# A change to a kernel

A Trainium2 kernel in raw Bass. Each change is traced through the code before it is run; then its result is given, and at the end why.

## The inputs

From the reference program:

~~~python
D_MODEL = 1024
BATCH = 1
SEQ = 256
DEPTH = 1
HEAD_DIM = 64
DIFF_WIDTH = D_MODEL // 2
DIFF_V_DIM = 2 * HEAD_DIM
N_DIFF_HEADS = DIFF_WIDTH // DIFF_V_DIM
MOBA_WIDTH = D_MODEL - DIFF_WIDTH
N_MOBA_HEADS = MOBA_WIDTH // HEAD_DIM
MIX_WIDTH = DIFF_WIDTH + MOBA_WIDTH
DQ_COLS = N_DIFF_HEADS * 2 * HEAD_DIM
DK_COLS = N_DIFF_HEADS * 2 * HEAD_DIM
DV_COLS = N_DIFF_HEADS * DIFF_V_DIM
MQ_COLS = N_MOBA_HEADS * HEAD_DIM
MK_COLS = N_MOBA_HEADS * HEAD_DIM
MV_COLS = N_MOBA_HEADS * HEAD_DIM
IN_WIDTH = DQ_COLS + DK_COLS + DV_COLS + MQ_COLS + MK_COLS + MV_COLS
Q_BLOCK = 128
MOBA_Q_BLOCK = 64
MOBA_BLOCK = 256
MOBA_TOPK = 3
N_BUCKETS = 32
MAX_DISTANCE = 128
N_BIAS_HEADS = N_DIFF_HEADS + N_MOBA_HEADS
N_GROUPS = 4
EXPERTS_PER_GROUP = 8
N_EXPERTS = N_GROUPS * EXPERTS_PER_GROUP
EXPERT_TOPK = 2
EXPERT_FF = D_MODEL // 2
EPS = 1e-6
NEG = -1e30
kernel_name = "hymba_diff_moba_hmoe_block"
_drawn_inputs = setup_inputs
def setup_inputs(seed: int = 0) -> dict:
    key = jax.random.key(seed)
    ks = jax.random.split(key, 24)
    f32 = jnp.float32
    nrm = lambda k, shape, s: jax.random.normal(k, shape, f32) * s
    gain = lambda k, shape: 1.0 + 0.05 * jax.random.normal(k, shape, f32)
    d = D_MODEL
    return {
        "x": nrm(ks[0], (BATCH, SEQ, d), 1.0),
        "c": nrm(ks[1], (BATCH, d), 1.0),
        "w_ada": nrm(ks[2], (DEPTH, d, 6 * d), 0.5 * d ** -0.5),
        "b_ada": nrm(ks[3], (DEPTH, 6 * d), 0.01),
        "pre_mix_gain": gain(ks[4], (DEPTH, d)),
        "post_mix_gain": gain(ks[5], (DEPTH, d)),
        "pre_ffn_gain": gain(ks[6], (DEPTH, d)),
        "post_ffn_gain": gain(ks[7], (DEPTH, d)),
        "w_in": nrm(ks[8], (DEPTH, d, IN_WIDTH), d ** -0.5),
        "lambda_q1": nrm(ks[9], (DEPTH, HEAD_DIM), 0.1),
        "lambda_k1": nrm(ks[10], (DEPTH, HEAD_DIM), 0.1),
        "lambda_q2": nrm(ks[11], (DEPTH, HEAD_DIM), 0.1),
        "lambda_k2": nrm(ks[12], (DEPTH, HEAD_DIM), 0.1),
        "diff_head_gain": gain(ks[13], (DEPTH, DIFF_V_DIM)),
        "w_out": nrm(ks[14], (DEPTH, MIX_WIDTH, d), MIX_WIDTH ** -0.5),
        "rel_bias": nrm(ks[15], (N_BUCKETS, N_BIAS_HEADS), 0.5),
        "w_group": nrm(ks[16], (DEPTH, d, N_GROUPS), d ** -0.5),
        "b_group": nrm(ks[17], (DEPTH, N_GROUPS), 0.01),
        "w_expert": nrm(ks[18], (DEPTH, d, N_EXPERTS), d ** -0.5),
        "b_expert": nrm(ks[19], (DEPTH, N_EXPERTS), 0.01),
        "w_gate": nrm(ks[20], (DEPTH, N_EXPERTS, d, EXPERT_FF), d ** -0.5),
        "w_up": nrm(ks[21], (DEPTH, N_EXPERTS, d, EXPERT_FF), d ** -0.5),
        "w_down": nrm(ks[22], (DEPTH, N_EXPERTS, EXPERT_FF, d), EXPERT_FF ** -0.5),
    }
def setup_inputs(seed=0):
    import zlib
    import numpy as np
    out = dict(_drawn_inputs(seed))
    spreads = {}
    factors = {'post_ffn_gain': 4.15,
     'lambda_q1': 8.0,
     'lambda_k1': 2.767,
     'b_group': 3.262,
     'b_expert': 2.959}
    for name, (base, spread) in spreads.items():
        noise = np.random.default_rng([zlib.crc32(name.encode()), seed]).standard_normal(out[name].shape)
        drawn = base * np.exp(spread * noise) if base else spread * noise
        out[name] = jnp.asarray(drawn.astype(out[name].dtype))
    for name, factor in factors.items():
        out[name] = (out[name] * factor).astype(out[name].dtype)
    return out
~~~

## The kernel

This version passes the check below. Parts that the changes do not touch are left out, as marked.

~~~python
import math
from contextlib import ExitStack
import concourse.bass as bass
from concourse import mybir
P = 128
SEQ, D = 256, 1024
TT = SEQ // P
DC = D // P
HEAD = 64
N_DIFF, N_MOBA = 4, 8
N_BIAS = N_DIFF + N_MOBA
PAIRS = N_DIFF + N_MOBA // 2
# ... lines 13 to 15 left out
FF = D // 2
# ... lines 17 to 42 left out
UNITS = prologue_units()
BASE = len(UNITS)
UNIT_AT = {u: n for n, u in enumerate(UNITS)}
ADA_ORDER = [u for u in UNITS if u[0] == "ada"]
def slot_of(n):
    return n % RING
# ... lines 49 to 64 left out
def build(nc, x, c, w_ada, b_ada, pre_mix_gain, post_mix_gain, pre_ffn_gain, post_ffn_gain, w_in,
# ... lines 66 to 70 left out
    with ctx:
        def sb(name, shape, dt=f32, at=ctx):
            return at.enter_context(nc.sbuf_tensor(name, shape, dt))
        def sem(name):
            return ctx.enter_context(nc.semaphore(name))
        W, WL = [], []
        for slot in range(RING):
            with nc.sbuf_tensor(f"W{slot}", [P, UW], f32) as w:
                W.append(w)
            WL.append(sb(f"WL{slot}", [P, UW], f32r))
        X = sb("X", [P, TT, D])
        with nc.sbuf_tensor("Hn", [P, TT, D], f32) as h:
            Hn = h
        HnL = sb("HnL", [P, UW], f32r)
        G2 = sb("G2", [P, D])
        ident = sb("ident", [P, P])
# ... lines 87 to 95 left out
        st = sb("st", [P, 64])
        epsb = sb("epsb", [P, 1])
# ... lines 98 to 120 left out
        gain = sb("gain", [P, 3, D], at=early)
        before = gain[:, 0, 0:P]
        qkT = sb("qkT", [P, 16, SEQ], at=early)
        hT = sb("hT", [P, DC, SEQ], at=early)
        MOD = sb("MOD", [P, 6 * D], at=early)
# ... lines 126 to 129 left out
        sq = MOD[:, 0:D]
        diag = MOD[:, D:2 * D].rearrange("p (n q) -> p n q", n=N_DIFF * TT)
        WH = [sb(f"WH{slot}", [P, UW], f32r) for slot in range(EARLY_SPLITS)]
        H3 = sb("H3", [P, 3, TT, D], bf16)
        GU = sb("GU", [P, 2 * FF])
# ... lines 135 to 138 left out
        YH = sb("YH", [P, D], f32r)
        YL = sb("YL", [P, D], f32r)
# ... lines 141 to 144 left out
        junk = W[0][:, 0:D]
        PS = ctx.enter_context(nc.psum_tensor("PS", [P, 8, 512], f32))
        OUT = PS[:, 0:4, :].rearrange("p (t n) f -> p t (n f)", t=TT)
        ACC = PS[:, 4:8, :].rearrange("p (t n) f -> p t (n f)", t=TT)
        line_dram = nc.dram_tensor("line_dram", [N_BIAS, 3 * P], f32).ap()
        unit_in = [sem(f"unit_in{s}") for s in range(RING)]
        spare_in = sem("spare_in")
        ada_used, first_used, win_used = sem("ada_used"), sem("first_used"), sem("win_used")
        first_in = {n: sem(f"first_in{n}") for n, unit in enumerate(UNITS) if unit[0] == "first"}
        bank_zero = sem("bank_zero")
        c_mm, gain_mm, gcol_ready, scale_mm, scale_ready, shift_mm, shift_ready, hT_act, hT_dve = (
            sem(n) for n in ("c_mm", "gain_mm", "gcol_ready", "scale_mm", "scale_ready", "shift_mm", "shift_ready", "hT_act", "hT_dve"))
        xT_mm = sem("xT_mm")
        x_in = [sem(f"x_in{t}") for t in range(TT)]
        c_in, ada_b_in, ada_b_rest, pre_gain_in, gain_in, tab_in, lam_in = (
            sem(n) for n in ("c_in", "ada_b_in", "ada_b_rest", "pre_gain_in", "gain_in", "tab_in", "lam_in"))
        router_in, hgain_in, line_out, toe_in = (sem(n) for n in ("router_in", "hgain_in", "line_out", "toe_in"))
        mod_zero, rest_zero, consts, table_set, pool_step = (sem(n) for n in ("mod_zero", "rest_zero", "consts", "table_set", "pool_step"))
        c_silu, mod_mm, mod_row = (sem(n) for n in ("c_silu", "mod_mm", "mod_row"))
        stat_sq, stat_std, stat_inv = sem("stat_sq"), sem("stat_std"), sem("stat_inv")
        h_ready, hT_mm, hT_ready = sem("h_ready"), sem("hT_mm"), sem("hT_ready")
        proj_ready, lam_sum, lam_exp, lam_ready = (sem(n) for n in ("proj_ready", "lam_sum", "lam_exp", "lam_ready"))
        score_mm, score_read, negmax, exp_ready, prob_ready = (sem(n) for n in ("score_mm", "score_read", "negmax", "exp_ready", "prob_ready"))
        pt_mm, pt_ready, pv_mm, y_ready = (sem(n) for n in ("pt_mm", "pt_ready", "pv_mm", "y_ready"))
        sq_mm, rms_ready, inv_rms, diag_ready, rms_mm, ydiff_ready = (
            sem(n) for n in ("sq_mm", "rms_ready", "inv_rms", "diag_ready", "rms_mm", "ydiff_ready"))
# ... lines 171 to 176 stand in the diff
        onehot_ready, prep_mm, gather_mm, scatT_ready, xt_ready = (
            sem(n) for n in ("onehot_ready", "prep_mm", "gather_mm", "scatT_ready", "xt_ready"))
        gu_read, gt_mm, silu_ready, hid_step, hid_ready = (
            sem(n) for n in ("gu_read", "gt_mm", "silu_ready", "hid_step", "hid_ready"))
        zero_ready, xh_ready, part_ready, rest_ready, h3_ready = (
            sem(n) for n in ("zero_ready", "xh_ready", "part_ready", "rest_ready", "h3_ready"))
        yh_ready, yl_ready, scat_mm = sem("yh_ready"), sem("yl_ready"), sem("scat_mm")
        gu_half, down_half, yh_half, yl_half = sem("gu_half"), sem("down_half"), sem("yh_half"), sem("yl_half")
        cur_ready, pass_shift, final_row, stored = sem("cur_ready"), sem("pass_shift"), sem("final_row"), sem("stored")
        final_scaled = sem("final_scaled")
        gained, warm = sem("gained"), sem("warm")
# ... lines 188 to 192 left out
        def output_chunk(g):
            return g if g < N_DIFF else 4 + g
# ... lines 195 to 222 left out
        def ring_slot(odd, u):
            return slot_of(BASE + UPE * odd + u)
# ... lines 225 to 240 left out
        def _(sp):
            def load(n, source):
                k = source.shape[1]
                sp.dma_start(W[slot_of(n)][:].rearrange("p (k f) -> p k f", k=k), source).then_inc(unit_in[slot_of(n)], 16)
            def wait_reader(n):
# ... lines 246 to 254 left out
                else:
                    sp.wait_ge(out_mm, TT)
            for n, (kind, a, b) in enumerate(UNITS):
                if n >= RING:
                    wait_reader(n - RING)
                    sp.wait_ge(unit_in[slot_of(n - IN_FLIGHT)], 16 * uses_of(n - IN_FLIGHT))
                elif n >= AHEAD:
                    sp.wait_ge(unit_in[n - AHEAD], 16)
                if kind == "first":
                    at = a * D + b // 2 * HALF
                    rows = w_ada[0].rearrange("(k p) n -> p k n", p=P)[:, 4 * (b % 2):4 * (b % 2) + 4, at:at + HALF]
                    for pair, landed in ((0, first_in[n]), (1, unit_in[n])):
                        sp.dma_start(W[n][:, 2 * pair * HALF:2 * (pair + 1) * HALF].rearrange("p (k f) -> p k f", k=2),
# ... lines 268 to 274 left out
            def stream(p):
# ... lines 276 to 285 left out
                if p == 0:
                    sp.wait_ge(h3_ready, TT)
                    sp.dma_start(Hn[:].rearrange("p t (two f) -> p (t two) f", two=2), unit_source(SPARE // UPE, SPARE % UPE)).then_inc(spare_in, 16)
# ... lines 289 to 299 left out
            for part in range(2 * TT):
                t, cols = part // 2, slice(part % 2 * 512, part % 2 * 512 + 512)
                sp.wait_ge(final_row, part + 1)
                sp.dma_start(out_v[:, t, cols], Hn[:, t, cols]).then_inc(stored, 16)
            sp.wait_ge(stored, 16 * 2 * TT)
        @block.gpsimd
        def _(pool):
# ... lines 307 to 309 left out
            nc.gpsimd.memset(epsb[:], EPS).then_inc(consts, 1)
# ... lines 311 to 320 left out
            nc.gpsimd.memset(MOD[:, 2 * D:], 0.0).then_inc(rest_zero, 1)
# ... lines 322 to 325 left out
            for lo, hi, b in spread:
                nc.gpsimd.tensor_scalar(line[:, P - 1 + lo:P + hi], ones[0:N_BIAS, 0:1].to_broadcast([N_BIAS, hi - lo + 1]),
                                        tabT[:, b:b + 1], None, ALU.mult).then_inc(table_set, 1)
# ... lines 329 to 331 left out
            pool.wait_ge(unit_in[slot_of(UNIT_AT["win", 2, 1])], 16 * uses_of(UNIT_AT["win", 2, 1]))
            pool.dma_start(toe[:], bass.AP(line_dram.tensor, 0, [[1, P], [3 * P, N_BIAS], [1, SEQ]])).then_inc(toe_in, 16)
            pool.wait_ge(unit_in[slot_of(UNIT_AT["win", 5, 1])], 16 * uses_of(UNIT_AT["win", 5, 1]))
            with nc.allow_non_contiguous_dma(reason="router columns"):
                pool.dma_start(gain[:, 1, :], on_all(post_mix_gain, D)).then_inc(gain_in, 16)
                pool.dma_start(gain[:, 2, :], on_all(pre_ffn_gain, D)).then_inc(gain_in, 16)
                pool.dma_start(G2[:], on_all(post_ffn_gain, D)).then_inc(gain_in, 16)
# ... lines 339 to 343 left out
            nc.gpsimd.tensor_copy(ident16[:], ident[:]).then_inc(consts, 1)
            nc.gpsimd.tensor_tensor(stack2[:], ident[:, 0:SLOTS], ident[:, SLOTS:P], ALU.add).then_inc(consts, 1)
# ... lines 346 to 352 left out
            nc.gpsimd.tensor_tensor(diag, ident[:].rearrange("p (o q) -> p o q", o=1).to_broadcast([P, n, P]),
                                    st[:, 56:56 + n].rearrange("p (n o) -> p n o", o=1).to_broadcast([P, n, P]),
                                    ALU.mult).then_inc(diag_ready, 1)
            pool.wait_ge(gain_in, 48)
            pool.wait_ge(mod_row, 1)
            nc.gpsimd.tensor_tensor(MOD[:, 2 * D:3 * D], MOD[:, 2 * D:3 * D], gain[:, 1, :], ALU.mult).then_inc(gained, 1)
            pool.wait_ge(mod_row, 3)
            nc.gpsimd.tensor_tensor(MOD[:, 4 * D:5 * D], MOD[:, 4 * D:5 * D], gain[:, 2, :], ALU.mult).then_inc(gained, 1)
            pool.wait_ge(mod_row, 4)
            nc.gpsimd.tensor_tensor(G2[:], G2[:], MOD[:, 5 * D:], ALU.mult).then_inc(gained, 1)
# ... lines 363 to 394 left out
        def _(act):
            def broadcast(row, n):
                return bass.AP(row.tensor, row.offset, [[0, P], [1, n]])
            with nc.allow_non_contiguous_dma(reason="small columns"):
                act.dma_start(cR, c.rearrange("b (k p) -> (b k) p", p=P)).then_inc(c_in, 16)
                act.dma_start(gainR, pre_mix_gain.rearrange("b (k p) -> (b k) p", p=P)).then_inc(pre_gain_in, 16)
                act.dma_start(scaleR, b_ada[:, D:2 * D].rearrange("b (k p) -> (b k) p", p=P)).then_inc(ada_b_in, 16)
                act.dma_start(shiftR, b_ada[:, 0:D].rearrange("b (k p) -> (b k) p", p=P)).then_inc(ada_b_in, 16)
                for t in range(TT):
                    act.dma_start(X[:, t, :], x[0, t * P:(t + 1) * P, :]).then_inc(x_in[t], 16)
# ... lines 405 to 408 left out
                act.dma_start(MOD[0:1, 2 * D:], b_ada[:, 2 * D:]).then_inc(ada_b_rest, 16)
                act.wait_ge(gain_mm, 1)
                nc.scalar.copy(gcols[:], PS[:, 1, 0:DC]).then_inc(gcol_ready, 1)
            def root_mean(n, source, squares):
                nc.scalar.activation(squares, source, ACT.Square, accum_out=st[:, n:n + 1]).then_inc(stat_sq, 1)
                act.wait_ge(stat_sq, n + 1)
                nc.scalar.activation(st[:, n:n + 1], st[:, n:n + 1], ACT.Sqrt, bias=epsb[:], scale=1.0 / D).then_inc(stat_std, 1)
            act.wait_ge(consts, 1)
            nc.scalar.activation(st[:, 14:15], epsb[:], ACT.Sqrt).then_inc(warm, 1)
# ... lines 418 to 420 left out
            for t in range(TT):
                act.wait_ge(stat_inv, t + 1)
                nc.scalar.mul(Hn[:, t, :], X[:, t, :], st[:, 48 + t:49 + t]).then_inc(h_ready, 1)
            act.wait_ge(xT_mm, 2 * TT)
            for half in range(2):
# ... lines 426 to 429 left out
                for k in (4 * half, 4 * half + 1):
                    nc.scalar.activation(hT[:, k, :], PS[:, 4 + k // 2, (k % 2) * SEQ:(k % 2 + 1) * SEQ], ACT.Identity,
                                         bias=shcol[:, k:k + 1], scale=scol[:, k:k + 1]).then_inc(hT_act, 1)
            def projection(half):
# ... lines 434 to 436 left out
                if b in (2, 5):
                    nc.scalar.copy(Hn[:, h, (b // 3) * 512:(b // 3) * 512 + 512], bank).then_inc(proj_ready, 1)
                else:
                    chunk = {0: 0, 1: 4, 3: 8, 4: 12}[b] + 2 * h
                    bank = bank.rearrange("p (s t) -> p s t", t=SEQ)
                    nc.scalar.mul(qkT[:, chunk:chunk + 2, :], bank,
                                  HEAD ** -0.5 if b in (0, 3) else 1.0).then_inc(proj_ready, 1)
            def exps(g):
                act.wait_ge(negmax, 2 * (g + 1))
                for m in range(2):
                    for t, cols in ((0, slice(0, P)), (1, slice(P, 3 * P))):
                        col = 16 + 8 * (g % 2) + 2 * t + m
                        nc.scalar.activation(S[:, g % 2, m, cols], S[:, g % 2, m, cols], ACT.Exp,
                                             bias=st[:, col:col + 1],
                                             accum_out=st[:, col + 4:col + 5]).then_inc(exp_ready, 1)
# ... lines 452 to 457 left out
            def outputs(g):
                act.wait_ge(pv_mm, g + 1)
                y = PS[:, value_bank(g), 0:SEQ]
                nc.scalar.copy(qkT[:, output_chunk(g), :], y).then_inc(y_ready, 1)
                if g < N_DIFF:
                    nc.scalar.activation(sq[:, g * SEQ:(g + 1) * SEQ], y, ACT.Square).then_inc(y_ready, 1)
# ... lines 464 to 474 left out
            nc.scalar.activation(st[:, 10:12], st[:, 8:10], ACT.Exp).then_inc(lam_exp, 1)
# ... lines 476 to 488 left out
            def mod_row_copy(part):
                act.wait_ge(mod_mm, part - 1)
                into = MOD[:, part * D:(part + 1) * D]
                if part == 4:
                    nc.scalar.activation(into, PS[:, 0:2, :].rearrange("p b f -> p (b f)"), ACT.Identity,
                                         bias=ones[:, 0:1]).then_inc(mod_row, 1)
# ... lines 495 to 506 left out
            nc.scalar.activation(st[:, 56:64], PS[:, 7, 0:N_DIFF * TT], ACT.Sqrt, bias=epsb[:],
                                 scale=1.0 / (2 * HEAD)).then_inc(rms_ready, 1)
# ... lines 509 to 513 left out
            def first_high(u):
                act.wait_ge(unit_in[ring_slot(0, u)], 16 * uses_of(BASE + u))
                nc.scalar.copy(WH[u][:], W[ring_slot(0, u)][:]).then_inc(hi_ready, 1)
            for u in range(EARLY_SPLITS):
                first_high(u)
            def h2_transposed(t):
                for g in (2 * t, 2 * t + 1):
                    act.wait_ge(hT_mm, g + 1)
                    nc.scalar.copy(hT[:, 4 * (g % 2):4 * (g % 2) + 4, t * P:(t + 1) * P],
                                   PS[:, 4 + g, :].rearrange("p (k t) -> p k t", k=4)).then_inc(hT_ready, 1)
# ... lines 524 to 537 stand in the diff
                act.wait_ge(rest_ready, t + 1)
                nc.scalar.copy(H3[:, 1, t, :], Hn[:, t, :]).then_inc(part_ready, 1)
            act.wait_ge(group_sub, 1)
            nc.scalar.activation(rt[:, 0, :, 0:N_GROUPS], rt[:, 0, :, 0:N_GROUPS], ACT.Exp).then_inc(group_exp, 1)
            first_high(4)
            act.wait_ge(pair_sub, 1)
            nc.scalar.activation(st[:, 44:46], st[:, 44:46], ACT.Exp).then_inc(pair_exp, 1)
            first_high(5)
            nc.scalar.activation(st[:, 15:16], epsb[:], ACT.Silu).then_inc(warm, 1)
            act.wait_ge(pos_mm, 1)
            def one_pass(p):
                if p:
                    act.wait_ge(scat_mm, N_EXPERTS * p)
                def split_high(i, odd, u):
# ... lines 552 to 557 left out
                    source = Hn[:].rearrange("p t f -> p (t f)") if is_spare(i, odd, u, p) else W[ring_slot(odd, u)][:]
                    nc.scalar.copy(WH[(UPE * odd + u) % SPLITS][:], source).then_inc(hi_ready, 1)
# ... lines 560 to 566 left out
                def gate_half(n):
                    act.wait_ge(split_used, n * UPE + 2)
                    nc.scalar.copy(GU[:, 0:FF], PS[:, 0, :]).then_inc(gu_half, 1)
                def up_half(n):
                    act.wait_ge(split_used, n * UPE + 4)
                    nc.scalar.copy(GU[:, FF:2 * FF], PS[:, 1, :]).then_inc(gu_read, 1)
                def last_output(half, units):
# ... lines 574 to 577 left out
                    nc.scalar.mul(YH[:, half * FF:(half + 1) * FF], PS[:, 2 + half, :], gcol[:, 1:2]).then_inc(yh_ready if half else yh_half, 1)
# ... lines 579 to 587 left out
                def pair(i):
                    for odd in (0, 1):
                        n = experts_before(i, odd, p)
                        turn = turn_in_pass(i, odd)
                        if turn:
# ... lines 593 to 596 left out
                        if turn or p:
                            slots(n, odd, turn == 2 or p)
                        split_high(i, odd, 2)
                        if turn:
# ... lines 601 to 603 left out
                        if not (turn or p):
# ... lines 605 to 611 left out
                nc.scalar.activation(st[:, 14:15], epsb[:], ACT.Sqrt).then_inc(warm, 1)
# ... lines 613 to 620 left out
            root_mean(6, ACC[:, 0, :], junk)
            act.wait_ge(final_scaled, 1)
            root_mean(7, ACC[:, 1, :], junk)
        @block.vector
        def _(dve):
            steps = [0]
            def link(ins):
                steps[0] += 1
                ins.then_inc(dve_step, 1)
                dve.wait_ge(dve_step, steps[0])
            def ada(n):
                _, a, k = ADA_ORDER[n]
                at = UNIT_AT[ADA_ORDER[n]]
                dve.wait_ge(unit_in[slot_of(at)], 16 * uses_of(at))
# ... lines 635 to 637 left out
                nc.vector.scalar_tensor_tensor(m, W[slot_of(at)][:, :], cS[:, k:k + 1], m,
                                               ALU.mult, ALU.add).then_inc(ada_used, 1)
            first_ops = [0]
            def first(part, k, half, begin=0, end=HALF):
# ... lines 642 to 648 left out
                if k == 0:
                    nc.vector.tensor_scalar(m, w, cS[:, k:k + 1], None, ALU.mult).then_inc(first_used, 1)
                    return
                nc.vector.scalar_tensor_tensor(m, w, cS[:, k:k + 1], m, ALU.mult, ALU.add).then_inc(first_used, 1)
            dve.wait_ge(c_silu, 1)
            def inverse(n):
                dve.wait_ge(stat_std, n + 1)
                nc.vector.reciprocal(st[:, 48 + n:49 + n], st[:, n:n + 1]).then_inc(stat_inv, 1)
            for half in range(2):
# ... lines 658 to 662 left out
                if half == 0:
                    inverse(0)
                    inverse(1)
# ... lines 666 to 668 left out
                four = slice(4 * half, 4 * half + 4)
                nc.vector.scalar_tensor_tensor(scol[:, four], PS[:, 2, 0:4], 1.0, gcols[:, four], ALU.add, ALU.mult).then_inc(scale_ready, 1)
# ... lines 671 to 676 left out
                link(nc.vector.tensor_copy(shcol[:, 4 * half + 2:4 * half + 4], PS[:, 2, 0:2]))
                for k in (4 * half + 2, 4 * half + 3):
                    nc.vector.tensor_scalar(hT[:, k, :], PS[:, 4 + k // 2, (k % 2) * SEQ:(k % 2 + 1) * SEQ],
                                            scol[:, k:k + 1], shcol[:, k:k + 1], ALU.mult, ALU.add).then_inc(hT_dve, 1)
# ... lines 681 to 684 left out
            link(nc.vector.tensor_tensor(lams[:, 0:2, :], lams[:, 0:2, :], lams[:, 2:4, :], ALU.mult))
            nc.vector.tensor_reduce(st[:, 8:10], lams[:, 0:2, :], AX.X, ALU.add).then_inc(lam_sum, 1)
# ... lines 687 to 689 left out
            link(nc.vector.tensor_tensor(st[:, 12:13], st[:, 11:12], st[:, 10:11], ALU.subtract))
            link(nc.vector.tensor_scalar(st[:, 13:14], st[:, 12:13], -LAMBDA_INIT, None, ALU.add))
            dve.wait_ge(hgain_in, 16)
            link(nc.vector.tensor_scalar(hgain[:], hgain[:], 1.0 - LAMBDA_INIT, None, ALU.mult))
            dve.wait_ge(toe_in, 16)
            def scores(g):
# ... lines 696 to 699 left out
                for t, cols, j in ((0, slice(0, P), slice(P - 1, None, -1)), (1, slice(P, 3 * P), slice(2 * P - 1, None, -1))):
                    if g < N_DIFF:
                        bias = toe[:, g:g + 1, j].to_broadcast([P, 2, cols.stop - cols.start])
                    else:
                        h = N_DIFF + 2 * (g - N_DIFF)
                        bias = toe[:, h:h + 2, j]
                    nc.vector.tensor_tensor(S[:, g % 2, :, cols], PS[:, 2:4, cols], bias, ALU.add).then_inc(score_read, 1)
                for t, cols in ((0, slice(0, P)), (1, slice(P, 3 * P))):
                    dve.wait_ge(score_read, 2 * g + 1 + t)
                    nc.vector.tensor_reduce(st[:, s0 + 2 * t:s0 + 2 * t + 2], S[:, g % 2, :, cols], AX.X, ALU.max,
                                            negate=True).then_inc(negmax, 1)
            def probabilities(g):
# ... lines 712 to 714 left out
                link(nc.vector.reciprocal(st[:, inv:inv + 4], st[:, s0 + 4:s0 + 8]))
                if g < N_DIFF:
                    for t in range(2):
                        link(nc.vector.tensor_tensor(st[:, 40 + t:41 + t], st[:, inv + 2 * t + 1:inv + 2 * t + 2], st[:, 13:14], ALU.mult))
                for t, cols in ((0, slice(0, P)), (1, slice(P, 3 * P))):
                    for m in range(2):
                        e = S[:, g % 2, m, cols]
                        r = st[:, inv + 2 * t + m:inv + 2 * t + m + 1]
                        if g < N_DIFF and m == 1:
                            r = st[:, 40 + t:41 + t]
                        ins = nc.vector.tensor_scalar(e, e, r, None, ALU.mult)
                        if g >= N_DIFF:
                            ins.then_inc(prob_ready, 1)
                        elif m == 1:
                            link(ins)
                    if g < N_DIFF:
                        nc.vector.tensor_tensor(S[:, g % 2, 0, cols], S[:, g % 2, 0, cols], S[:, g % 2, 1, cols],
                                                ALU.add).then_inc(prob_ready, 2)
# ... lines 733 to 740 left out
            nc.vector.reciprocal(st[:, 56:64], st[:, 56:64]).then_inc(inv_rms, 1)
            def scale_diff(half):
                dve.wait_ge(rms_mm, half + 1)
                yd = qkT[:, 2 * half:2 * half + 2, :].rearrange("p h t -> p (h t)")
                nc.vector.scalar_tensor_tensor(yd, yd, hgain[:], PS[:, 7, :], ALU.mult, ALU.mult).then_inc(ydiff_ready, 1)
            scale_diff(0)
            scale_diff(1)
            def first_low(u):
                dve.wait_ge(hi_ready, u + 1)
                nc.vector.tensor_tensor(WL[ring_slot(0, u)][:], W[ring_slot(0, u)][:], WH[u][:].bitcast(f32),
                                        ALU.subtract).then_inc(lo_ready, 1)
# ... lines 752 to 771 stand in the diff
                nc.vector.tensor_tensor(Hn[:, t, :], Hn[:, t, :], H3[:, 0, t, :], ALU.subtract).then_inc(rest_ready, 1)
            nc.vector.memset(GU[:, 0:256], 0.0).then_inc(zero_ready, 1)
            def last_part(t):
# ... lines 775 to 780 stand in the diff
            g4 = lambda k: rt[:, k, :, 0:N_GROUPS]
            def spread(v, n):
                return v.rearrange("p (t o) -> p t o", o=1).to_broadcast([P, TT, n])
            def first_of(vals, most, k, n):
                a, b = rt[:, k, :, 0:n], rt[:, k + 1, :, 0:n]
                link(nc.vector.tensor_tensor(a, vals, spread(most, n), ALU.is_equal))
                link(nc.vector.tensor_tensor(b, a, num32[:, :, 0:n], ALU.mult))
                link(nc.vector.tensor_reduce(st[:, 46:48], b, AX.X, ALU.min))
                link(nc.vector.tensor_tensor(a, num32[:, :, 0:n], spread(st[:, 46:48], n), ALU.is_equal))
                return a
            dve.wait_ge(logit_mm, 1)
            link(nc.vector.tensor_copy(L, PS[:, 0, 0:TT * 36].rearrange("p (t n) -> p t n", t=TT)))
            gm, gw, m1, m2, d, t1 = (st[:, a:a + 2] for a in (32, 34, 36, 38, 44, 40))
            link(nc.vector.tensor_reduce(gm, G, AX.X, ALU.max))
            nc.vector.tensor_tensor(g4(0), G, spread(gm, N_GROUPS), ALU.subtract).then_inc(group_sub, 1)
            gsel = first_of(G, gm, 1, N_GROUPS)
            link(nc.vector.tensor_scalar(g4(3), gsel, -1.0, -NEG, ALU.add, ALU.mult))
            link(nc.vector.tensor_tensor(R[4].rearrange("p t (g j) -> p t g j", g=N_GROUPS),
                                         E.rearrange("p t (g j) -> p t g j", g=N_GROUPS),
                                         g4(3).rearrange("p t (g o) -> p t g o", o=1).to_broadcast([P, TT, N_GROUPS, PER_GROUP]),
                                         ALU.add))
            link(nc.vector.tensor_reduce(m1, R[4], AX.X, ALU.max))
            o1 = first_of(R[4], m1, 5, N_EXPERTS)
            link(nc.vector.scalar_tensor_tensor(R[7], o1, 3.0 * NEG, R[4], ALU.mult, ALU.add))
            link(nc.vector.tensor_reduce(m2, R[7], AX.X, ALU.max))
# ... lines 806 to 812 stand in the diff
            place = PS[:, 1, 0:TT * N_EXPERTS].rearrange("p (t n) -> p t n", t=TT)
            link(nc.vector.scalar_tensor_tensor(R[1], place, 1.0, m16[:], ALU.add, ALU.mult))
            link(nc.vector.tensor_scalar(posm[:, :, 0:N_EXPERTS], R[1], -1.0, None, ALU.add))
            for t in range(TT):
                nc.vector.tensor_scalar(OH[:, 0, t, :], slot_no[:], PG[:, 0, 0, t:t + 1], None, ALU.is_equal).then_inc(first_onehot, 1)
            nc.vector.tensor_reduce(maxcnt[:], PS[0:1, 1, 64:64 + N_EXPERTS], AX.X, ALU.max).then_inc(placed, 1)
            def gate_parts():
                dve.wait_ge(group_exp, 1)
                link(nc.vector.tensor_reduce(gw, g4(0), AX.X, ALU.add))
                link(nc.vector.reciprocal(gw, gw))
                dve.wait_ge(pair_exp, 1)
                link(nc.vector.tensor_scalar(t1, d, 1.0, None, ALU.add))
                link(nc.vector.reciprocal(t1, t1))
                link(nc.vector.tensor_tensor(t1, t1, gw, ALU.mult))
                link(nc.vector.tensor_tensor(d, d, t1, ALU.mult))
                link(nc.vector.tensor_tensor(R[6], o1, spread(t1, N_EXPERTS), ALU.mult))
                link(nc.vector.tensor_tensor(R[9], o2, spread(d, N_EXPERTS), ALU.mult))
                link(nc.vector.tensor_tensor(R[3], R[6], R[9], ALU.add))
                for part in range(3):
                    if part < 2:
                        link(nc.vector.tensor_copy(gate16[:], R[3]))
                        link(nc.vector.tensor_copy(gates(part), gate16[:]))
                        link(nc.vector.tensor_tensor(R[3], R[3], gates(part), ALU.subtract))
# ... lines 836 to 838 left out
            def one_pass(p):
                if p:
                    dve.wait_ge(scat_mm, N_EXPERTS * p)
                    dve.wait_ge(onehot_ready, (TT + 1) * N_EXPERTS * p)
                    nc.vector.tensor_scalar(PG[:, :, 0, :], PG[:, :, 0, :], -float(SLOTS), None, ALU.add).then_inc(pass_shift, 1)
                def split_low(i, odd, u):
# ... lines 845 to 848 left out
                    source, low = W[ring_slot(odd, u)][:], WL[ring_slot(odd, u)][:]
                    if is_spare(i, odd, u, p):
                        source, low = Hn[:].rearrange("p t f -> p (t f)"), HnL[:]
                    nc.vector.tensor_tensor(low, source,
                                            WH[(UPE * odd + u) % SPLITS][:].bitcast(f32), ALU.subtract).then_inc(lo_ready, 1)
                def output_low(buf, done):
                    dve.wait_ge(yh_ready, done)
                    nc.vector.scalar_tensor_tensor(YL[:], PS[:, 2:4, :].rearrange("p b f -> p (b f)"), gcol[:, buf:buf + 1],
                                                   YH[:].bitcast(f32), ALU.mult, ALU.subtract).then_inc(yl_ready, 1)
                def last_output(half, done):
                    cols = slice(half * FF, (half + 1) * FF)
# ... lines 860 to 863 left out
                    nc.vector.scalar_tensor_tensor(YL[:, cols], PS[:, 2 + half, :], gcol[:, 1:2], YH[:, cols].bitcast(f32),
                                                   ALU.mult, ALU.subtract).then_inc(yl_ready if half else yl_half, 1)
                def tokens_low(n):
                    dve.wait_ge(xh_ready, n + 1)
                    nc.vector.tensor_tensor(XT[:, :, 1, :], PS[:, 2, :].rearrange("p (k s) -> p k s", k=DC),
                                            XT[:, :, 0, :].bitcast(f32), ALU.subtract).then_inc(xt_ready, 1)
                def hidden(n):
# ... lines 871 to 873 left out
                    nc.vector.tensor_tensor(HT[:, :, 0, :], SG[:].rearrange("p (k s) -> p k s", k=FC),
                                            PS[:, 0, FC * SLOTS:].rearrange("p (k s) -> p k s", k=FC), ALU.mult).then_inc(hid_step, 1)
                    nc.vector.tensor_tensor(whole, SG[:], PS[:, 0, FC * SLOTS:], ALU.mult).then_inc(hid_step, 1)
                    dve.wait_ge(hid_step, n * 2 + 2)
                    nc.vector.tensor_tensor(HT[:, :, 1, :], HID[:], HT[:, :, 0, :].bitcast(f32), ALU.subtract).then_inc(hid_ready, 1)
                def pair(i):
                    for odd in (0, 1):
                        n = experts_before(i, odd, p)
                        turn = turn_in_pass(i, odd)
                        tokens_low(n)
                        if turn:
# ... lines 885 to 890 left out
                        if turn:
# ... lines 892 to 906 left out
            nc.vector.tensor_tensor(Hn[:, 1, :], ACC[:, 1, :], G2[:], ALU.mult).then_inc(final_scaled, 1)
            dve.wait_ge(stat_sq, 7)
            link(nc.vector.tensor_tensor(Hn[:, 0, :], ACC[:, 0, :], G2[:], ALU.mult))
            dve.wait_ge(final_scaled, 1)
            for t in range(TT):
                inverse(6 + t)
                dve.wait_ge(stat_inv, 7 + t)
                for half in range(2):
                    cols = slice(half * 512, half * 512 + 512)
                    nc.vector.scalar_tensor_tensor(Hn[:, t, cols], Hn[:, t, cols], st[:, 54 + t:55 + t], X[:, t, cols],
                                                   ALU.mult, ALU.add).then_inc(final_row, 1)
        @block.tensor
        def _(pe):
            def arrived(unit):
                at = UNIT_AT[unit]
                pe.wait_ge(unit_in[slot_of(at)], 16 * uses_of(at))
# ... lines 923 to 934 left out
            def transpose_h(t, before_h, bank):
                pe.wait_ge(h_ready, before_h + t + 1)
                for half in range(2):
                    for k in range(4):
                        last = nc.tensor.transpose(PS[:, bank + 2 * t + half, k * P:(k + 1) * P],
                                                   Hn[:, t, (4 * half + k) * P:(4 * half + k + 1) * P], ident[:])
                    last.then_inc(hT_mm, 1)
# ... lines 942 to 986 left out
            for t in range(TT):
                pe.wait_ge(h_ready, t + 1)
# ... lines 989 to 1051 left out
            def transpose_probabilities(g):
# ... lines 1053 to 1055 left out
                for m in range(1 if g < N_DIFF else 2):
                    for n in range(3):
                        last = nc.tensor.transpose(PS[:, 4 + m, n * P:(n + 1) * P], S[:, g % 2, m, n * P:(n + 1) * P], ident[:])
                last.then_inc(pt_mm, 1)
            def weigh_values(g):
# ... lines 1061 to 1068 left out
                if g < N_DIFF:
                    jobs = [(0, slice(0, P), Hn[:, 0, g * P:(g + 1) * P], Hn[:, 1, g * P:(g + 1) * P])]
                else:
                    jobs = []
                    for m in range(2):
                        c0 = 512 + (2 * (g - N_DIFF) + m) * HEAD
                        jobs.append((m, slice(64 * m, 64 * m + 64), Hn[:, 0, c0:c0 + HEAD], Hn[:, 1, c0:c0 + HEAD]))
# ... lines 1076 to 1115 left out
            for n in range(N_DIFF * TT):
                last = nc.tensor.matmul(PS[:, 7, n:n + 1], sq[:, n * P:(n + 1) * P], ones[:, 0:1], start=True, stop=True)
            last.then_inc(sq_mm, 1)
            def project_out(t, rows, begin, end):
                for k in rows:
                    arrived(("wout", k // 2, 0))
                    for half in range(2):
                        wo = W[slot_of(UNIT_AT["wout", k // 2, 0])][:, (k % 2) * D + half * 512:(k % 2) * D + half * 512 + 512]
                        last = nc.tensor.matmul(PS[:, 2 * t + half, :], qkT[:, output_chunk(k), t * P:(t + 1) * P], wo,
                                                start=(begin and k == rows[0]), stop=(end and k == rows[-1]))
                if end:
                    last.then_inc(out_mm, 1)
# ... lines 1128 to 1135 left out
            project_out(1, [4], True, False)
# ... lines 1137 to 1140 left out
            project_out(1, [5], False, False)
            sum_part(4)
            weigh_values(7)
            values_out(6)
            project_out(1, [6], False, False)
            sum_part(5)
            spread_inverse(0)
            values_out(7)
            project_out(1, [7], False, False)
            spread_inverse(1)
            pe.wait_ge(mod_row, 4)
# ... lines 1152 to 1158 stand in the diff
            pe.wait_ge(router_in, 64)
# ... lines 1160 to 1166 stand in the diff
                for k in range(DC):
                    nc.tensor.matmul(lg, hT[:, k, t * P:(t + 1) * P], wr[:, k, :], start=(k == 0), stop=False)
                last = nc.tensor.matmul(lg, ones[0:1, :], brow[0:1, :], start=False, stop=True)
            last.then_inc(logit_mm, 1)
            turn_over(9, 3)
            pe.wait_ge(consts, 9)
            pe.wait_ge(routed, 1)
            m0, m1 = m16[:, 0, :], m16[:, 1, :]
            E = N_EXPERTS
# ... lines 1176 to 1183 left out
            turn_over(2, 3)
            pe.wait_ge(h3_ready, TT)
            def one_pass(p):
                def gather(n, buf, turn):
                    if turn or p:
# ... lines 1189 to 1191 left out
                    if turn == 2 or p:
# ... lines 1193 to 1222 left out
                def scatter(n, buf):
                    for y, ready in ((YH, yh_ready), (YL, yl_ready)):
                        pe.wait_ge(ready, n + 1)
# ... lines 1226 to 1240 left out
                def last_down(n):
                    pe.wait_ge(hid_ready, n + 1)
                    for half in range(2):
                        for u in (4, 5):
                            for high in (True, False):
                                pe.wait_ge(hi_ready if high else lo_ready, n * UPE + u + 1)
                                w = WH[(UPE + u) % SPLITS][:] if high else WL[ring_slot(0, UPE + u)][:]
                                for kk in range(2):
                                    k = 2 * (u - 4) + kk
                                    at = kk * D + half * FF
                                    last = nc.tensor.matmul(PS[:, 2 + half, :], HT[:, k, :, :].rearrange("p a s -> p (a s)"),
                                                            w[:, at:at + FF], start=(k == 0 and high), stop=(k == FC - 1 and not high))
# ... lines 1253 to 1255 left out
                def last_scatter(n):
                    for half in range(2):
                        for y, ready, part in ((YH, yh_ready, yh_half), (YL, yl_ready, yl_half)):
                            if half == 0:
                                pe.wait_ge(part, p + 1)
                            else:
                                pe.wait_ge(ready, n + 1)
                            for t in range(TT):
                                last = nc.tensor.matmul(PS[:, 4 + 2 * t + half, :], ST[:, 1, t * P:(t + 1) * P],
                                                        y[:, half * FF:(half + 1) * FF],
                                                        start=False, stop=True, skip_group_check=True)
                    last.then_inc(scat_mm, 1)
                def gate_up(n, i, odd):
                    pe.wait_ge(xt_ready, n + 1)
# ... lines 1270 to 1289 left out
                        unit(n * UPE + u, UPE * odd + u, False, into)
                def pair(i):
                    for odd in (0, 1):
                        n = experts_before(i, odd, p)
                        turn = turn_in_pass(i, odd)
                        gather(n, odd, turn)
                        if turn:
                            transpose_up(n - 1)
                        if turn or p:
                            prepare(n, odd)
# ... lines 1300 to 1308 stand in the diff
                end = N_EXPERTS * (p + 1)
                transpose_up(end - 1)
                scatter(end - 2, 0)
                last_down(end - 1)
                last_scatter(end - 1)
            all_passes(pe, one_pass)
_INS = ["x", "c", "w_ada", "b_ada", "pre_mix_gain", "post_mix_gain", "pre_ffn_gain", "post_ffn_gain", "w_in",
        "lambda_q1", "lambda_k1", "lambda_q2", "lambda_k2", "diff_head_gain", "w_out", "rel_bias",
        "w_group", "b_group", "w_expert", "b_expert", "w_gate", "w_up", "w_down"]
_OUT = ((1, 256, 1024), "float32")
# ... lines 1319 to 1333 left out
~~~

## The check

Each version is built for the chip and then run in the instruction-level simulator with its race detector on. The run must end, and the outputs must be finite and agree with the reference within bounds. A version can fail by a data race, a semaphore race, a deadlock, NaN or inf, wrong values, a read of memory that it has not written, or a refusal by the build. The simulator fills memory that was never written with NaN and refuses most reads of bytes that still belong to an earlier tile.

## Change 1, to the kernel above

~~~diff
--- before.py
+++ after.py
@@ -171,6 +171,7 @@
         out_mm, x2_ready, logit_mm, dve_step = (sem(n) for n in ("out_mm", "x2_ready", "logit_mm", "dve_step"))
         group_sub, group_exp, pair_sub, pair_exp = (sem(n) for n in ("group_sub", "group_exp", "pair_sub", "pair_exp"))
         gate_turned = sem("gate_turned")
+        out_half, y_sq, y_sum, h_half = sem("out_half"), sem("y_sq"), sem("y_sum"), sem("h_half")
         first_onehot, gates_ready, pg_filled = (sem(n) for n in ("first_onehot", "gates_ready", "pg_filled"))
         routed, pos_mm, placed = (sem(n) for n in ("routed", "pos_mm", "placed"))
         hi_ready, lo_ready, split_used = sem("hi_ready"), sem("lo_ready"), sem("split_used")
@@ -524,14 +525,30 @@
             def first_part(t):
                 act.wait_ge(h_ready, 3 + t)
                 nc.scalar.copy(H3[:, 0, t, :], Hn[:, t, :]).then_inc(part_ready, 1)
-            for t in range(TT):
-                act.wait_ge(out_mm, t + 1)
-                root_mean(2 + 2 * t, OUT[:, t, :], sq)
-                if t:
-                    h2_transposed(0)
-                    first_part(0)
-                act.wait_ge(x2_ready, t + 1)
-                root_mean(3 + 2 * t, X[:, t, :], sq)
+            def half_square(n, source, half):
+                cols = slice(half * FF, half * FF + FF)
+                nc.scalar.activation(sq[:, cols], source[:, cols], ACT.Square, accum_out=st[:, 16 + n:17 + n]).then_inc(y_sq, 1)
+            def half_root(n, count):
+                act.wait_ge(y_sum, count)
+                nc.scalar.activation(st[:, n:n + 1], st[:, n:n + 1], ACT.Sqrt, bias=epsb[:], scale=1.0 / D).then_inc(stat_std, 1)
+            act.wait_ge(out_mm, 1)
+            root_mean(2, OUT[:, 0, :], sq)
+            act.wait_ge(x2_ready, 1)
+            root_mean(3, X[:, 0, :], sq)
+            act.wait_ge(out_half, 1)
+            act.wait_ge(stat_sq, 4)
+            half_square(0, OUT[:, 1, :], 0)
+            act.wait_ge(out_mm, 2)
+            half_square(1, OUT[:, 1, :], 1)
+            half_root(4, 1)
+            h2_transposed(0)
+            act.wait_ge(y_sq, 2)
+            act.wait_ge(x2_ready, 2)
+            half_square(2, X[:, 1, :], 0)
+            act.wait_ge(x2_ready, 3)
+            half_square(3, X[:, 1, :], 1)
+            half_root(5, 2)
+            first_part(0)
             first_part(1)
             h2_transposed(1)
             for t in range(TT):
@@ -752,20 +769,47 @@
             for u in range(EARLY_SPLITS):
                 first_low(u)
             dve.wait_ge(gained, 3)
-            for t in range(TT):
-                n = 2 + 2 * t
-                dve.wait_ge(stat_sq, n + 1)
-                link(nc.vector.tensor_tensor(Hn[:, t, :], OUT[:, t, :], MOD[:, 2 * D:3 * D], ALU.mult))
-                inverse(n)
-                dve.wait_ge(stat_inv, n + 1)
-                nc.vector.scalar_tensor_tensor(X[:, t, :], Hn[:, t, :], st[:, 48 + n:49 + n], X[:, t, :],
+            dve.wait_ge(stat_sq, 3)
+            link(nc.vector.tensor_tensor(Hn[:, 0, :], OUT[:, 0, :], MOD[:, 2 * D:3 * D], ALU.mult))
+            inverse(2)
+            dve.wait_ge(stat_inv, 3)
+            nc.vector.scalar_tensor_tensor(X[:, 0, :], Hn[:, 0, :], st[:, 50:51], X[:, 0, :], ALU.mult, ALU.add).then_inc(x2_ready, 1)
+            dve.wait_ge(x2_ready, 1)
+            link(nc.vector.tensor_tensor(Hn[:, 0, :], X[:, 0, :], MOD[:, 4 * D:5 * D], ALU.mult))
+            inverse(3)
+            dve.wait_ge(stat_inv, 4)
+            nc.vector.scalar_tensor_tensor(Hn[:, 0, :], Hn[:, 0, :], st[:, 51:52], MOD[:, 3 * D:4 * D],
+                                           ALU.mult, ALU.add).then_inc(h_ready, 1)
+            def row_half(half):
+                return slice(half * FF, half * FF + FF)
+            def row_sum(n, squares):
+                dve.wait_ge(y_sq, squares)
+                nc.vector.tensor_tensor(st[:, n:n + 1], st[:, 14 + squares:15 + squares], st[:, 15 + squares:16 + squares],
+                                        ALU.add).then_inc(y_sum, 1)
+            def scaled_out(half):
+                dve.wait_ge(y_sq, half + 1)
+                cols = row_half(half)
+                return nc.vector.tensor_tensor(Hn[:, 1, cols], OUT[:, 1, cols], MOD[:, 2 * D + half * FF:2 * D + half * FF + FF], ALU.mult)
+            link(scaled_out(0))
+            row_sum(4, 2)
+            link(scaled_out(1))
+            inverse(4)
+            dve.wait_ge(stat_inv, 5)
+            for half in range(2):
+                cols = row_half(half)
+                nc.vector.scalar_tensor_tensor(X[:, 1, cols], Hn[:, 1, cols], st[:, 52:53], X[:, 1, cols],
                                                ALU.mult, ALU.add).then_inc(x2_ready, 1)
-                dve.wait_ge(x2_ready, t + 1)
-                link(nc.vector.tensor_tensor(Hn[:, t, :], X[:, t, :], MOD[:, 4 * D:5 * D], ALU.mult))
-                inverse(n + 1)
-                dve.wait_ge(stat_inv, n + 2)
-                nc.vector.scalar_tensor_tensor(Hn[:, t, :], Hn[:, t, :], st[:, 49 + n:50 + n], MOD[:, 3 * D:4 * D],
-                                               ALU.mult, ALU.add).then_inc(h_ready, 1)
+            for half in range(2):
+                cols = row_half(half)
+                dve.wait_ge(x2_ready, 2 + half)
+                link(nc.vector.tensor_tensor(Hn[:, 1, cols], X[:, 1, cols], MOD[:, 4 * D + half * FF:4 * D + half * FF + FF], ALU.mult))
+            row_sum(5, 4)
+            inverse(5)
+            dve.wait_ge(stat_inv, 6)
+            for half in range(2):
+                cols = row_half(half)
+                nc.vector.scalar_tensor_tensor(Hn[:, 1, cols], Hn[:, 1, cols], st[:, 53:54], MOD[:, 3 * D + half * FF:3 * D + half * FF + FF],
+                                               ALU.mult, ALU.add).then_inc(h_ready if half else h_half, 1)
             for t in range(TT):
                 dve.wait_ge(hT_mm, 2 * (t + 1))
                 dve.wait_ge(part_ready, t + 1)
@@ -775,6 +819,7 @@
                 dve.wait_ge(part_ready, TT + t + 1)
                 nc.vector.tensor_tensor(H3[:, 2, t, :], Hn[:, t, :], H3[:, 1, t, :], ALU.subtract).then_inc(h3_ready, 1)
             last_part(0)
+            last_part(1)
             R = [rt[:, k, :, :] for k in range(10)]
             L = logits[:]
             G, E = L[:, :, 0:N_GROUPS], L[:, :, N_GROUPS:]
@@ -806,7 +851,6 @@
             nc.vector.tensor_tensor(d, m2, m1, ALU.subtract).then_inc(pair_sub, 1)
             o2 = first_of(R[7], m2, 8, N_EXPERTS)
             nc.vector.tensor_tensor(m16[:], o1, o2, ALU.add).then_inc(routed, 1)
-            last_part(1)
             dve.wait_ge(pg_filled, 1)
             dve.wait_ge(routed, 1)
             dve.wait_ge(pos_mm, 1)
@@ -1152,7 +1196,12 @@
             project_out(0, [4, 5, 6, 7], True, False)
             pe.wait_ge(ydiff_ready, 2)
             project_out(0, [0, 1, 2, 3], False, True)
-            project_out(1, [0, 1, 2, 3], False, True)
+            for half in range(2):
+                for k in range(4):
+                    arrived(("wout", k // 2, 0))
+                    wo = W[slot_of(UNIT_AT["wout", k // 2, 0])][:, (k % 2) * D + half * 512:(k % 2) * D + half * 512 + 512]
+                    last = nc.tensor.matmul(PS[:, 2 + half, :], qkT[:, output_chunk(k), P:2 * P], wo, start=False, stop=(k == 3))
+                last.then_inc(out_mm if half else out_half, 1)
             def turn_over(n, bank):
                 for i in range(n):
                     nc.tensor.matmul(PS[:, bank, 0:P], ident[:], ident[:], start=True, stop=True)
@@ -1160,7 +1209,14 @@
             for t in range(TT):
                 if t:
                     turn_over(4, 7)
-                transpose_h(t, 2, 4)
+                    for half, ready, count in ((0, h_half, 1), (1, h_ready, 4)):
+                        pe.wait_ge(ready, count)
+                        for k in range(4):
+                            last = nc.tensor.transpose(PS[:, 6 + half, k * P:(k + 1) * P],
+                                                       Hn[:, 1, (4 * half + k) * P:(4 * half + k + 1) * P], ident[:])
+                        last.then_inc(hT_mm, 1)
+                else:
+                    transpose_h(0, 2, 4)
                 turn_over(1, 1 if t else 7)
                 pe.wait_ge(hT_ready, 2 * (t + 1))
                 lg = PS[:, 0, t * 36:(t + 1) * 36]
@@ -1300,9 +1356,12 @@
                         if turn == 2:
                             scatter(n - 2, odd)
                         if turn:
-                            pe.wait_ge(xt_ready, n + 1)
+                            if turn == 2 or p:
+                                pe.wait_ge(xt_ready, n + 1)
                             if turn == 1 and not p:
                                 pe.wait_ge(scatT_ready, 2)
+                                turn_over(3, 3)
+                                pe.wait_ge(xt_ready, n + 1)
                             down(n - 1, 1 - odd)
                         gate_up(n, i, odd)
                 by_pairs(pe, pair)
~~~

### Trace

1. Hunks in order.
 - New semaphores `out_half`, `y_sq`, `y_sum`, `h_half`.
 - ACT: the loop with four `root_mean` calls (n = 2, 4, 3, 5) becomes `root_mean(2)`, `root_mean(3)`, four `half_square` calls into st columns 16 to 19, and `half_root(4, 1)`, `half_root(5, 2)`. `h2_transposed(0)` and `first_part(0)` move.
 - DVE: the t loop is unrolled. Row 1 works in 512-column halves, with `row_sum` writing st columns 4 and 5.
 - DVE: `last_part(1)` moves ahead of the routing.
 - PE: the last four chunks of the row-1 output projection go half by half into banks 2 and 3, with `out_half` then `out_mm`.
 - PE: the row-1 transposes into banks 6 and 7 wait on `h_half`, then `h_ready`.
 - PE: the `xt_ready` wait moves for turn 1 of pass 0, behind a `turn_over(3, 3)`.

2. Indices of the sums. `half_square(n)` writes `st[:, 16 + n:17 + n]`. `row_sum(4, 2)` reads `st[:, 14 + squares:15 + squares]`, which is column 16, and column 17. `row_sum(5, 4)` reads 18 and 19. The outputs are st[4] and st[5], which `half_root(4, 1)` and `half_root(5, 2)` read after y_sum 1 and 2. `inverse(4)` and `inverse(5)` write columns 52 and 53, which the later lines read. Columns 16 to 19 belonged to the score statistics of even g. The exps that read them are earlier on ACT, and DVE's reciprocal of the sums precedes this code through the output projection. The indices agree.

3. Does half a row of PSUM collide? `OUT[:, 1, :]` is banks 2 and 3. PE finishes bank 2 with `out_half` and continues in bank 3. ACT waits `out_half` 1 and reads bank 2, and waits `out_mm` 2 before bank 3. DVE's `scaled_out(half)` waits `y_sq` half + 1, so it reads a bank after ACT has left it. The PSUM page forbids two engines in one bank and quadrant together; here each pair is in different banks or ordered by a wait. The accumulation stays `start=False` on the groups that `project_out(1, [4], True, False)` opened, one per bank, so no other group's bits are cleared.

4. Scratch `sq`. `half_square(0)` overwrites columns that `root_mean(3)` wrote, behind `act.wait_ge(stat_sq, 4)`. `half_square(2)` and `half_square(3)` follow `act.wait_ge(y_sq, 2)`. Ordered.

5. Row-1 chain on DVE. `link(scaled_out(0))`, `row_sum(4, 2)`, `link(scaled_out(1))`, then `inverse(4)` waits stat_std 5. The std count is 0, 1, 2, 3 from `root_mean` and a fifth from `half_root(4, 1)`, so it arrives. The X halves raise x2_ready to 2 and 3, and ACT waits those same numbers. The second multiply of each half waits `x2_ready` 2 + half. The final stores raise `h_half` to 1 and `h_ready` to 4. PE's transposes wait exactly these, and `first_part(1)` waits h_ready 4. That copy also reads the half signalled by `h_half`; VectorE is a strict FIFO and the half was issued first. No cycle shows here: `h2_transposed(0)` needs hT_mm 2, which needs h_ready 3, which DVE raises before the row-1 work.

6. `last_part(1)` moved earlier. It needs part_ready TT + 2 = 4, raised by ACT's second part loop after `rest_ready` 2. Neither depends on `group_sub`, which ACT waits for only afterwards. The early move closes without a cycle.

7. PE in turn 1 of pass 0: `scatT_ready` 2, then `turn_over(3, 3)` writes bank 3, then `xt_ready`. `tokens_low` reads bank 2 only. Whether `prepare` leaves something unread in bank 3 is in left-out lines, but the scatT wait stands before the write. `down` still follows the xt wait. Nothing printed shows a fault.

8. Waits that go with the removed blocks: who counted `stat_sq`? `root_mean` holds `.then_inc(stat_sq, 1)` followed by `act.wait_ge(stat_sq, n + 1)`. Before the change calls 0 to 5 give six increments, and `root_mean(6, ACC[:, 0, :], junk)` makes the seventh and waits for 7. After the change n = 4 and n = 5 are replaced: `half_square` raises `y_sq` and `half_root` raises only `stat_std`. So does anything else give `stat_sq` two increments? The printed lines hold the one incrementing place, inside `root_mean`, and the diff adds none.

9. The count after the change. Calls 0 and 1 give 2 (their lines are left out, but `root_mean(2)` waits for 3 with its own increment and passed before). `root_mean(2)` gives 3, wait 3 met. `root_mean(3)` gives 4, wait 4 met, and `act.wait_ge(stat_sq, 4)` is met. At the tail, `root_mean(6, ...)` raises it to 5 and then ACT waits `stat_sq` ≥ 7. The only further increment is `root_mean(7)`'s, which stands behind this wait on the same ACT stream. ACT stops there.

10. Others at the tail. DVE raises `final_scaled`, then stands at `dve.wait_ge(stat_sq, 7)`, with the value 5. `final_row` is never raised, so SP stands at `sp.wait_ge(final_row, 1)`. No engine can move. Could lines 613 to 620 hold two stray increments? In the passing code they would have let `root_mean(6)`'s wait pass before its square was done, so the old exact count of 7 speaks against it.

11. Weighing. Steps 2 to 7 show no race or bad value before the tail; the unseen bank 3 use is only possible. The missing two `stat_sq` increments stop ACT, DVE and SP on every schedule. The forecast is a hang in the final root mean, at `act.wait_ge(stat_sq, 7)`.

Verdict before the run: it deadlocks (chance of passing: 4 in 100).

### Result

The version deadlocked.

~~~text
DeadlockException: Deadlock detected!
simulate(): machine quiescent with 10 timeline(s) still parked — deadlock:
  Core 0: ACT waits for an instruction of its own.
  The program has branches, so an instruction said to be still to come may never run.
  Core 0: ACT is stuck at I-2305 (Activation, kernel.py:416): stat_sq (Sem156) is 5 and must be >= 7. ACT I-2307 (Activation, kernel.py:414) would add 1, but comes 1 instruction after this wait, on the same engine.
  Core 0: PE is stuck at I-7906 (EventSemaphore, just after kernel.py:1320): barrier_Pool_Activation_PE_DVE_SP_release (Sem97) is 0 and must be >= 1. PL I-7913 (EventSemaphore) would add 4, but comes 1 instruction after I-7912, where PL is stuck.
  Core 0: SP is stuck at I-619 (DMACopy, kernel.py:304): final_row (Sem227) is 0 and must be >= 1. DVE I-3559 (TensorScalarPtr, kernel.py:960) would add 1, but comes 3 instructions after I-3553, where DVE is stuck; 3 more instructions would add to it.
  Core 0: DVE is stuck at I-3553 (TensorTensor, kernel.py:953): stat_sq (Sem156) is 5 and must be >= 7. ACT I-2307 (Activation, kernel.py:414) would add 1, but comes 1 instruction after I-2305, where ACT is stuck.
  Core 0: PL is stuck at I-7912 (EventSemaphore): barrier_Pool_Activation_PE_DVE_SP_gather (Sem96) is 1 and mus
~~~

## Why change 1 failed

Another version passed the same check. Against the failing version:

~~~diff
--- before.py
+++ after.py
@@ -527,7 +527,7 @@
                 nc.scalar.copy(H3[:, 0, t, :], Hn[:, t, :]).then_inc(part_ready, 1)
             def half_square(n, source, half):
                 cols = slice(half * FF, half * FF + FF)
-                nc.scalar.activation(sq[:, cols], source[:, cols], ACT.Square, accum_out=st[:, 16 + n:17 + n]).then_inc(y_sq, 1)
+                nc.scalar.activation(sq[:, cols], source[:, cols], ACT.Square, accum_out=st[:, 16 + n:17 + n]).then_inc(stat_sq if half else y_sq, 1)
             def half_root(n, count):
                 act.wait_ge(y_sum, count)
                 nc.scalar.activation(st[:, n:n + 1], st[:, n:n + 1], ACT.Sqrt, bias=epsb[:], scale=1.0 / D).then_inc(stat_std, 1)
@@ -542,7 +542,7 @@
             half_square(1, OUT[:, 1, :], 1)
             half_root(4, 1)
             h2_transposed(0)
-            act.wait_ge(y_sq, 2)
+            act.wait_ge(stat_sq, 5)
             act.wait_ge(x2_ready, 2)
             half_square(2, X[:, 1, :], 0)
             act.wait_ge(x2_ready, 3)
@@ -782,16 +782,17 @@
                                            ALU.mult, ALU.add).then_inc(h_ready, 1)
             def row_half(half):
                 return slice(half * FF, half * FF + FF)
-            def row_sum(n, squares):
-                dve.wait_ge(y_sq, squares)
-                nc.vector.tensor_tensor(st[:, n:n + 1], st[:, 14 + squares:15 + squares], st[:, 15 + squares:16 + squares],
-                                        ALU.add).then_inc(y_sum, 1)
+            def row_sum(n):
+                dve.wait_ge(y_sq, n - 3)
+                dve.wait_ge(stat_sq, n + 1)
+                a = 16 + 2 * (n - 4)
+                nc.vector.tensor_tensor(st[:, n:n + 1], st[:, a:a + 1], st[:, a + 1:a + 2], ALU.add).then_inc(y_sum, 1)
             def scaled_out(half):
-                dve.wait_ge(y_sq, half + 1)
+                dve.wait_ge(stat_sq if half else y_sq, 5 if half else 1)
                 cols = row_half(half)
                 return nc.vector.tensor_tensor(Hn[:, 1, cols], OUT[:, 1, cols], MOD[:, 2 * D + half * FF:2 * D + half * FF + FF], ALU.mult)
             link(scaled_out(0))
-            row_sum(4, 2)
+            row_sum(4)
             link(scaled_out(1))
             inverse(4)
             dve.wait_ge(stat_inv, 5)
@@ -803,7 +804,7 @@
                 cols = row_half(half)
                 dve.wait_ge(x2_ready, 2 + half)
                 link(nc.vector.tensor_tensor(Hn[:, 1, cols], X[:, 1, cols], MOD[:, 4 * D + half * FF:4 * D + half * FF + FF], ALU.mult))
-            row_sum(5, 4)
+            row_sum(5)
             inverse(5)
             dve.wait_ge(stat_inv, 6)
             for half in range(2):
~~~

The rule comes from the code: in `root_mean` the square carries `.then_inc(stat_sq, 1)` and is followed by `act.wait_ge(stat_sq, n + 1)`, so its argument n doubles as the count of squares already made. Before the change, calls 0 to 5 gave six increments, and the call with n = 6 made the seventh and waited for 7. The change replaces calls 4 and 5 by four `half_square` calls that raise only `y_sq`, and by `half_root`, which raises only `stat_std`.

The count is then 4 after `root_mean(3, X[:, 0, :], sq)`, and `root_mean(6, ACC[:, 0, :], junk)` raises it to 5 and waits for 7. The message prints exactly this: ACT I-2305, `stat_sq` 5, needed 7. The next increment, I-2307, stands behind that wait. DVE stands at `dve.wait_ge(stat_sq, 7)`, so `final_row` stays 0 and SP parks too.

The repair's `.then_inc(stat_sq if half else y_sq, 1)` gives back two increments, one for each second half, so the count that `root_mean(6, ...)` reaches is 7 again; the waits in `act.wait_ge(stat_sq, 5)`, `row_sum` and `scaled_out` are recounted to match. That cures it. A chip would hang as well (not run): the debugging page names unsatisfiable semaphore waits as a cause of hangs.

The trace in hindsight. The forecast was right, and by the real cause. Steps 8 and 9 decided it: the two lost `stat_sq` increments, then the recount 4, 5, against a wait for 7; the message prints the same 5 and 7. Step 10 named the DVE and SP stops as printed. 

Among the steps resting on left-out lines: step 9 for calls 0 and 1, step 10 for lines 613 to 620, and step 7 for `prepare` and bank 3. The printed value 5 settles the doubts of steps 9 and 10: no stray increment exists. The passing version keeps the added `turn_over(3, 3)`, so in the simulator step 7's doubt came to nothing. Step 3 and step 5 recount correctly.

To carry over. When calls to a helper that increments a semaphore and waits for a count built from its argument are replaced by other code, recount that semaphore at every later call and wait, here the tail's `root_mean(6, ...)`, `root_mean(7, ...)` and `dve.wait_ge(stat_sq, 7)`.
